# A change to a kernel

A Trainium2 kernel in Tile. Each change is traced through the code before it is run; then its result is given, and at the end why.

## The inputs

From the reference program:

~~~python
D_MODEL = 1024
BATCH = 1
SEQ = 128
DEPTH = 2
DEC_BATCH = 1
DEC_SEQ = 512
PAST_LEN = 128
GRID_W = 64
N_EVEN = (DEPTH + 1) // 2
N_ODD = DEPTH // 2
ADA_CHUNKS = 6
EPS = 1e-6
D_S5 = D_MODEL // 2
S5_GROUP_CH = 16
S5_GROUPS = D_S5 // S5_GROUP_CH
S5_STATE = 64
S5_MIN_DECAY = 1e-4
S5_DT_MIN = 1e-3
S5_DT_MAX = 1e-1
D_NA = D_MODEL // 2
NA_HEAD_DIM = 64
NA_HEADS = D_NA // NA_HEAD_DIM
NA_WIN_ROWS = 8
NA_WIN_COLS = 16
D_INNER = 2 * D_MODEL
SSD_HEAD_DIM = 64
SSD_HEADS = D_INNER // SSD_HEAD_DIM
SSD_GROUPS = 4
SSD_HEADS_PER_GROUP = SSD_HEADS // SSD_GROUPS
SSD_STATE = 128
SSD_CHUNK = 128
SSD_CONV = 5
SSD_DT_MIN = 1e-3
SSD_DT_MAX = 1e-1
SSD_CONV_DIM = D_INNER + 2 * SSD_GROUPS * SSD_STATE
SSD_IN_DIM = D_INNER + SSD_CONV_DIM + 2 * SSD_HEADS
D_FF = -(-(8 * D_MODEL) // (3 * 256)) * 256
kernel_name = 'hybrid_s5_natten_ssd_prefix_diffusion_step'
_first_inputs = setup_inputs
_narrow_inputs = setup_inputs
~~~

The reference program's inputs, by name, type and shape:

~~~text
x_prompt: float32 [1, 128, 1024]
x_sample: float32 [1, 512, 1024]
cache_na_k: float32 [1, 1, 8, 128, 64]
cache_na_v: float32 [1, 1, 8, 128, 64]
state_s5_re: float32 [1, 1, 2, 32, 64]
state_s5_im: float32 [1, 1, 2, 32, 64]
state_ssd: float32 [1, 1, 2, 32, 64, 128]
c: float32 [1, 1024]
c_ctx: float32 [1024]
norm_mix_g: float32 [2, 1024]
norm_ffn_g: float32 [2, 1024]
ada_w: float32 [2, 1024, 6144]
ada_b: float32 [2, 6144]
ffn_w_gate: float32 [2, 1024, 2816]
ffn_w_up: float32 [2, 1024, 2816]
ffn_w_down: float32 [2, 2816, 1024]
ev_w_in: float32 [1, 1024, 2048]
ev_w_out: float32 [1, 1024, 1024]
s5_a_re: float32 [1, 2, 32, 64]
s5_a_im: float32 [1, 2, 32, 64]
s5_log_dt: float32 [1, 2, 32]
s5_b_re: float32 [1, 2, 32, 64, 16]
s5_b_im: float32 [1, 2, 32, 64, 16]
s5_c_re: float32 [1, 2, 32, 16, 64]
s5_c_im: float32 [1, 2, 32, 16, 64]
s5_d: float32 [1, 512]
s5_w_glu: float32 [1, 512, 512]
na_rpb: float32 [1, 8, 15, 31]
od_w_in: float32 [1, 1024, 5184]
od_conv_w: float32 [1, 5, 3072]
od_conv_b: float32 [1, 3072]
ssd_a_log: float32 [1, 2, 32]
ssd_dt_bias: float32 [1, 2, 32]
ssd_d: float32 [1, 32]
ssd_norm_g: float32 [1, 2048]
od_w_out: float32 [1, 2048, 1024]
final_norm_g: float32 [1024]
~~~

## The kernel

This version passes the check below. Parts that the changes do not touch are left out, as marked.

~~~python
import numpy as np
from contextlib import ExitStack, contextmanager
from itertools import chain, islice
import concourse.bass as bass
import concourse.tile as tile
from concourse import mybir
F32 = mybir.dt.float32
F32R = mybir.dt.float32r
BF16 = mybir.dt.bfloat16
AF = mybir.ActivationFunctionType
OP = mybir.AluOpType
PSUM = bass.MemoryType.PSUM
DRAM = bass.MemoryType.DRAM
NS, NP = 512, 128
T = NS + NP
G = T + 4
GH = G // 2
TH = T // 2
PG = NS + 4
SEGS = ((0, NS, 0), (NS, T, PG))
EPS = 1e-6
NFF = 22
FF_PARTS = ((0, 8), (8, 15), (15, 22))
BLK = 2592
NBLK, NBIG = 12, 2
ADA_EARLY = 6
NEG = -1e30
VECS = [("norm_mix_g", 16), ("norm_ffn_g", 16), ("final_norm_g", 8), ("ada_b", 96),
        ("od_conv_w", 120), ("od_conv_b", 24), ("ssd_norm_g", 16)]
VOFF = {}
# ... lines 31 to 34 left out
VW = _o
def fmajor(a):
    a = np.asarray(a)
    return np.ascontiguousarray(a.reshape(-1, a.shape[-1] // 128, 128).transpose(2, 0, 1).reshape(128, -1))
def slabs(w):
    k, m = w.shape
    return np.ascontiguousarray(w.reshape(k // 128, 128, m // 128, 128).transpose(2, 1, 0, 3).reshape(m // 128, 128, k))
def neighbourhood_bias(rpb):
    out = np.zeros((8, 128, 896), np.float32)
    qc, qr = np.divmod(np.arange(128), 8)
    for q0, k0, nk, at in ((0, 0, 24, 0), (16, 8, 32, 320), (48, 40, 24, 704)):
        kc, kr = np.divmod(np.arange(nk * 8), 8)
        w, r = (qc + q0)[:, None], qr[:, None]
        c, s = (kc + k0)[None], kr[None]
        start = np.clip(w - 8, 0, 48)
        ok = (c >= start) & (c < start + 16)
        v = rpb[:, s - r + 7, np.clip(c - w, -15, 15) + 15]
        out[:, :, at:at + nk * 8] = np.where(ok[None], v, np.float32(NEG))
    return out
# ... lines 54 to 107 left out
class Kernel:
    def __init__(self, tc, I, O, ctx):
        self.tc, self.nc, self.I, self.O = tc, tc.nc, I, O
        nc = self.nc
        pool = lambda name, bufs, **kw: ctx.enter_context(tc.tile_pool(name=name, bufs=bufs, **kw))
# ... lines 113 to 119 left out
        self.ident = c.tile([128, 128], F32, name="ident")
        self.vecs = c.tile([128, VW], F32, name="vecs")
        self.ones = c.tile([128, 1], F32, name="ones")
        nc.vector.memset(self.ones, 1.0)
        self.eps = c.tile([128, 1], F32, name="eps")
        nc.vector.memset(self.eps, EPS)
        self.mod = [c.tile([128, 48, 2], F32, name=f"mod{l}") for l in range(2)]
        self.rext = c.tile([128, G], F32, name="rext")
    def blk(self, name, shape, dtype=F32):
        return self.arena.tile([128] + list(shape), dtype, name=name, tag="blk")
    def big(self, name, shape, dtype=F32):
        return self.arena.tile([128] + list(shape), dtype, name=name, tag="big", bufs=NBIG)
    def blks(self, name, n, shape, dtype=F32):
        return [self.blk(f"{name}{i}", shape, dtype) for i in range(n)]
    def psum(self):
        return self.pm.tile([128, 512], F32, name="pm")
    @contextmanager
    def behind(self, *engines):
        last = {}
        for i in self.nc.cur_bb.bb.instructions:
            last[i.engine] = i
        with ExitStack() as es:
            for e in engines:
                es.enter_context(self.tc.issue_after(last[e.engine]))
            yield
    def load_consts(self):
        self.nc.sync.dma_start(self.ident, self.I["ident"])
        self.nc.sync.dma_start(self.vecs, self.I["vecs"])
        self.condf = self.const.tile([128, 8, 2], F32, name="condf")
        self.nc.sync.dma_start(self.condf, self.I["cond_f"])
        self.nc.scalar.activation(self.condf, self.condf, AF.Silu)
        self.s5s = self.blk("s5s", [40, 64])
        self.nc.sync.dma_start(self.s5s[:, 0:3], self.I["s5p"])
        self.sgn = self.const.tile([128, 2], F32, name="s5sgn")
        self.nc.sync.dma_start(self.sgn, self.I["sgn"])
    def vec(self, name):
        o, w = VOFF[name]
        return self.vecs[:, o:o + w]
    def tt(self, e, o, a, b, op):
        e.tensor_tensor(o, a, b, op=op)
        return o
    def split(self, hi, lo, x):
        self.nc.scalar.activation(hi, x, AF.Copy)
        self.nc.vector.tensor_tensor(lo, x, hi.bitcast(F32), op=OP.subtract)
    def load_cond(self):
        nc = self.nc
        self.condr = self.blk("condr", [BLK])[:1]
        nc.sync.dma_start(self.condr[:, :2048], self.I["cond"])
        nc.vector.memset(self.condr[:, 2048:2176], 1.0)
    def spread_cond(self):
        nc = self.nc
        self.cond = self.blk("cond", [2, 1024])
        cond = self.cond.rearrange("p s n -> p (s n)")
        for i in range(4):
            ps = self.psum()
            nc.tensor.matmul(ps, self.condr[:, 2048:2176], self.condr[:, i * 512:i * 512 + 512], start=True, stop=True)
            nc.scalar.activation(cond[:, i * 512:i * 512 + 512], ps, AF.Silu)
    def ada_stage(self):
        nc, I = self.nc, self.I
        slot = lambda n: self.wpool.tile([128, 8, 128], F32, name=n, **({"bufs": 2} if n == "wraw" else {})).rearrange("p k m -> p (k m)")
# ... lines 180 to 191 left out
        for j in range(4):
            nc.sync.dma_start(large[:, j], I["ada_w"][j])
            self.shw.append(large[:, j])
        self.shk = []
        for i, b in enumerate((large[:, 4], slot("whi"), slot("wlo"), slot("wraw"))):
            b = b.rearrange("p (k n) -> p k n", k=2)
            nc.sync.dma_start(b, I["ada_sh"][2 * i:2 * i + 2].rearrange("k p n -> p k n"))
            self.shk += [b[:, 0], b[:, 1]]
    def ada_rows(self, w, at):
        nc = self.nc
        n = w[0].shape[-1] // 512
        acc = self.mm.tile([128, 2, 512], F32, name="acc")
        ps = [acc[:, h] for h in range(n)]
        for k in range(8):
            for h in range(n):
                nc.tensor.matmul(ps[h][:2], self.condf[:, k], w[k][:, h * 512:h * 512 + 512], start=k == 0, stop=k == 7)
            yield
        row = self.blk("adar", [1024])[:2]
        for h in range(n):
            nc.scalar.activation(row[:, h * 512:h * 512 + 512], ps[h][:2], AF.Copy)
        pt = self.psum()
        for j in range(4 * n):
            nc.tensor.transpose(pt[:, 2 * j:2 * j + 2], row[:, j * 128:j * 128 + 128], self.ident[:2, :2])
        b = self.vec("ada_b")[:, at:at + 4 * n]
        nc.vector.tensor_tensor(self.mod[0][:, at:at + 4 * n], pt[:, :8 * n].rearrange("p (k s) -> p k s", s=2),
                                b[:, :, None].to_broadcast([128, 4 * n, 2]), op=OP.add)
        yield
    def ada_tile(self, layer, j, w, junk=None):
        nc = self.nc
        for s in range(2):
            if junk is None:
                junk = self.small.tile([128, 512], F32, name="junk", bufs=1).bitcast(BF16)
            nc.vector.tensor_tensor_reduce(out=junk, in0=w, in1=self.cond[:, s], scale=1.0, scalar=0.0,
                                           op0=OP.mult, op1=OP.add, accum_out=self.mod[layer][:, j, s:s + 1])
    def ada(self, layer, tiles):
        nc = self.nc
        for j in tiles:
            w = self.adar[:, self.adai % 5]
            self.adai += 1
            nc.sync.dma_start(w, self.I["ada_w"][layer * 48 + j - 12])
            self.ada_tile(layer, j, w)
            if j < 24 and layer == 0:
                self.ada_bias(0, j, j + 1)
            elif j % 8 == 7:
                self.ada_bias(layer, j - 7, j + 1)
    def ada_bias(self, layer, q, r, eng=None):
        b = self.vec("ada_b")[:, layer * 48 + q:layer * 48 + r]
        m = self.mod[layer][:, q:r]
        self.tt(eng or self.nc.vector, m, m, b[:, :, None].to_broadcast([128, r - q, 2]), OP.add)
    def load_w(self, src, nk, mw=128):
        raw = self.raw_w(src, nk, mw)
        return self.split_w(raw, nk, mw)
    def raw_w(self, src, nk, mw=128):
        raw = self.wpool.tile([128, 8, 128], F32, name="wraw", bufs=2)
        self.nc.sync.dma_start(raw[:, :nk, :mw], src.rearrange("p (k m) -> p k m", m=mw))
        return raw
    def split_w(self, raw, nk, mw=128):
        hi = self.wpool.tile([128, 8, 128], F32R, name="whi")
        lo = self.wpool.tile([128, 8, 128], F32R, name="wlo")
        self.split(hi[:, :nk, :mw], lo[:, :nk, :mw], raw[:, :nk, :mw])
        return hi, lo
    def gemm(self, w, xt, nk, n, mw=128, k0=0, total=None, ps=None):
        nc = self.nc
        total = nk if total is None else total
        if ps is None:
            ps = self.mm.tile([128, 2, 512], F32, name="acc")
        hi, lo = w
        for k in range(nk):
            xh, xl = xt(k0 + k)
            for q, (a, b) in enumerate(((hi, xh), (hi, xl), (lo, xh))):
                for h in range(2):
                    nc.tensor.matmul(ps[:mw, h, :n], a[:, k, :mw], b[:, h * n:(h + 1) * n],
                                     start=k0 + k == 0 and q == 0, stop=k0 + k == total - 1 and q == 2)
        return ps
    def norm_begin(self, layer, gname, shift, scale):
        nc = self.nc
        g = self.vec(gname)[:, layer * 8:layer * 8 + 8]
        m = self.mod[layer]
        self.amul = self.small.tile([128, 8, 2], F32, name="amul")
        nc.vector.scalar_tensor_tensor(self.amul, m[:, scale * 8:scale * 8 + 8], 1.0,
                                       g[:, :, None].to_broadcast([128, 8, 2]), op0=OP.add, op1=OP.mult)
        self.xh = self.blks("xh", 2, [4, G], F32R)
        self.xl = self.blks("xl", 2, [4, G], F32R)
        sh = self.small.tile([128, 8, 4], F32, name="shp")
        nc.vector.memset(sh, 0.0)
        nc.vector.tensor_copy(sh[:, :, :2], m[:, shift * 8:shift * 8 + 8])
        for i in range(2):
            self.split(self.xh[i][:, :, NS:PG], self.xl[i][:, :, NS:PG], sh[:, i * 4:i * 4 + 4])
        self.squares_begin()
    def xt(self, k):
        return self.xh[k // 4][:, k % 4], self.xl[k // 4][:, k % 4]
    def squares_begin(self):
        b = self.blk("ssq", [3, T])
        self.ssq, self.sq = b[:, 0], (b[:, 1], b[:, 2])
    def square(self, k, xk, eng=None):
        nc = self.nc
        if k == 0:
            nc.scalar.activation(self.ssq, xk, AF.Square)
        else:
            sq = self.sq[k % 2]
            nc.scalar.activation(sq, xk, AF.Square)
            self.tt(eng or (nc.vector if k == 7 else nc.gpsimd), self.ssq, self.ssq, sq, OP.add)
    def norm_tile(self, k, xk):
        nc = self.nc
        self.square(k, xk)
        xh, xl = self.xt(k)
        for s, (a, b, d) in enumerate(SEGS):
            sc = self.amul[:, k, s:s + 1]
            oh, ol = xh[:, d:d + b - a], xl[:, d:d + b - a]
            nc.scalar.activation(oh, xk[:, a:b], AF.Copy, scale=sc)
            nc.vector.scalar_tensor_tensor(ol, xk[:, a:b], sc, oh.bitcast(F32), op0=OP.mult, op1=OP.subtract)
    def row_rstd(self, width, chunks):
        nc = self.nc
        n = len(chunks)
        ps = self.psum()
        for i, c in enumerate(chunks):
            nc.tensor.matmul(ps[:, i:i + 1], self.ssq[:, c * 128:(c + 1) * 128], self.ones, start=True, stop=True)
        sd = self.small.tile([128, 5], F32, name="sd")
        nc.scalar.activation(sd[:, :n], ps[:, :n], AF.Sqrt, bias=self.eps, scale=1.0 / width)
        rs = self.small.tile([128, 5], F32, name="rs")
        nc.vector.reciprocal(rs[:, :n], sd[:, :n])
        return rs
    def rstd(self, width, out_s, out_p):
        nc = self.nc
        rs = self.row_rstd(width, range(5))
        pb = self.psum()
        for c in range(4):
            nc.tensor.transpose(pb[:, c * 128:(c + 1) * 128], rs[:, c:c + 1].to_broadcast([128, 128]), self.ident)
        nc.scalar.activation(out_s, pb, AF.Copy)
        pb = self.psum()
        nc.tensor.transpose(pb[:, :128], rs[:, 4:5].to_broadcast([128, 128]), self.ident)
        nc.scalar.activation(out_p, pb[:, :128], AF.Copy)
    def norm_end(self):
        self.rstd(1024, self.rext[:, :NS], self.rext[:, PG:])
    def scaled(self, t, ps):
        self.nc.vector.tensor_tensor(t.rearrange("p (h n) -> p h n", h=2), ps[:, :, :GH],
                                     self.rext.rearrange("p (h n) -> p h n", h=2), op=OP.mult)
        return t
    def residual(self, xk, ps, m, gate, part=None):
        nc = self.nc
        if part is not None:
            t = self.rsd[:, m % 2]
            nc.vector.tensor_tensor(t.rearrange("p (h n) -> p h n", h=2), ps[:, :, :TH],
                                    part.rearrange("p (h n) -> p h n", h=2), op=OP.add)
            nc.gpsimd.tensor_tensor(t, t, self.rext2, op=OP.mult)
            for s, (a, b, _) in enumerate(SEGS):
                nc.vector.scalar_tensor_tensor(xk[:, a:b], t[:, a:b], gate[:, m, s:s + 1], xk[:, a:b], op0=OP.mult, op1=OP.add)
            return
        for s, pv, a, b in ((0, ps[:, 0, :TH], 0, TH), (0, ps[:, 1, :NS - TH], TH, NS), (1, ps[:, 1, NS - TH:TH], NS, T)):
            nc.vector.scalar_tensor_tensor(xk[:, a:b], pv, gate[:, m, s:s + 1], xk[:, a:b], op0=OP.mult, op1=OP.add)
    def load_x(self, src=None):
        src = self.I["x"] if src is None else src
        self.x = self.big("x", [8, T])
        for k in range(8):
            self.nc.sync.dma_start(self.x[:, k], src[:, k])
    def xk(self, k):
        return self.x[:, k]
    def ffn(self, layer, fill=None, after=None):
        nc = self.nc
        gate = self.mod[layer][:, 40:48]
        for f0, f1 in FF_PARTS:
            nf = f1 - f0
            hh = self.blks("hh", 2, [4, T], F32R)
            hl = self.blks("hl", 2, [4, T], F32R)
            ht = lambda k: (hh[k // 4][:, k % 4], hl[k // 4][:, k % 4])
            for f in range(f0, f1):
                if fill:
                    fill(f)
                wg = self.load_w(self.I["ffn_w_gate"][layer * NFF + f], 8)
                pg = self.gemm(wg, self.xt, 8, GH)
                wu = self.load_w(self.I["ffn_w_up"][layer * NFF + f], 8)
                pu = self.gemm(wu, self.xt, 8, GH)
                wk = self.blk("ffw", [BLK])
                tg = self.scaled(wk[:, :G], pg)
                tu = self.scaled(wk[:, G:2 * G], pu)
                sg, hd = wk[:, 2 * G:2 * G + T], wk[:, 2 * G + T:2 * G + 2 * T]
                for s, (a, b, d) in enumerate(SEGS):
                    nc.scalar.activation(sg[:, a:b], tg[:, d:d + b - a], AF.Silu, bias=tg[:, NS + s:NS + s + 1])
                    nc.vector.scalar_tensor_tensor(hd[:, a:b], tu[:, d:d + b - a], tu[:, NS + s:NS + s + 1],
                                                   sg[:, a:b], op0=OP.add, op1=OP.mult)
                self.split(*ht(f - f0), hd)
            last = f1 == NFF
            if last and after is None:
                self.ffn_end(layer, f0, nf, ht)
                return
            if last:
                after[0]()
            for m in range(8):
                wd = self.load_w(self.I["ffn_w_down"][layer * 8 + m][:, f0 * 128:f1 * 128], nf)
                pd = self.gemm(wd, ht, nf, TH)
                self.residual(self.xk(m), pd, m, gate)
                if last:
                    after[1](m, self.xk(m))
            if last:
                after[2]()
    def ffn_end(self, layer, f0, nf, ht):
        nc = self.nc
        gate, g = self.mod[layer][:, 40:48], self.vec("final_norm_g")
        self.squares_begin()
        ws = []
        for a, b in ((0, 384), (384, T)):
            n = b - a
            for m in range(8):
                if len(ws) == m:
                    raw = self.raw_w(self.I["ffn_w_down"][layer * 8 + m][:, f0 * 128:(f0 + nf) * 128], nf)
                    if m < 5:
                        t = self.blk("wd", [2, nf, 128], F32R)
                        ws.append((t[:, 0], t[:, 1]))
                        self.split(t[:, 0], t[:, 1], raw[:, :nf])
                    else:
                        ws.append(self.split_w(raw, nf))
                hi, lo = ws[m]
                ps = self.mm.tile([128, 2, 512], F32, name="acc")[:, 0]
                for k in range(nf):
                    xh, xl = ht(k)
                    for q, (w, x) in enumerate(((hi, xh), (hi, xl), (lo, xh))):
                        nc.tensor.matmul(ps[:, :n], w[:, k], x[:, a:b], start=k == 0 and q == 0, stop=k == nf - 1 and q == 2)
                for s, (c, d, _) in enumerate(SEGS):
                    c, d = max(a, c), min(b, d)
                    if c < d:
                        x = self.x[:, m, c:d]
                        nc.vector.scalar_tensor_tensor(x, ps[:, c - a:d - a], gate[:, m, s:s + 1], x, op0=OP.mult, op1=OP.add)
                x, acc, sq = self.x[:, m, a:b], self.ssq[:, a:b], self.sq[m % 2][:, a:b]
                nc.scalar.activation(sq if m else acc, x, AF.Square)
                if m:
                    self.tt(nc.vector if m == 7 else nc.gpsimd, acc, acc, sq, OP.add)
            rs = self.row_rstd(1024, range(a // 128, b // 128))
            pb = self.psum()
            for c in range(n // 128):
                nc.tensor.transpose(pb[:, c * 128:(c + 1) * 128], rs[:, c:c + 1].to_broadcast([128, 128]), self.ident)
            for i in range(0, 8, 2):
                y = self.blk("yfin", [2, n])
                for j in range(2):
                    nc.vector.scalar_tensor_tensor(y[:, j], self.x[:, i + j, a:b], g[:, i + j:i + j + 1], pb[:, :n], op0=OP.mult, op1=OP.mult)
                nc.sync.dma_start(self.O["y"][:, i:i + 2, a:b], y)
    def ssd_dt(self, ps):
        nc, v = self.nc, self.nc.vector
        b = self.blk("dtf", [BLK])
        t = b[:64, :G]
        v.tensor_tensor(t.rearrange("p (h n) -> p h n", h=2), ps[:64, :, :GH],
                        self.rext[:64].rearrange("p (h n) -> p h n", h=2), op=OP.mult)
        par = self.small.tile([64, 4], F32, name="dtp", bufs=1)
        nc.sync.dma_start(par[:, :2], self.I["dtp"])
        nc.scalar.activation(par[:, 2:3], par[:, 1:2], AF.Exp)
        v.tensor_scalar(par[:, 3:4], par[:, 2:3], -1.0, None, op0=OP.mult)
        bs = self.small.tile([64, 2], F32, name="dtb", bufs=1)
        v.tensor_scalar(bs, t[:, NS:NS + 2], par[:, 0:1], None, op0=OP.add)
        x = b[:64, G:G + T]
        e = b[:64, G + T:G + 2 * T]
        q = b[:64, :T]
        for s, (a, c, d) in enumerate(SEGS):
            v.tensor_scalar(x[:, a:c], t[:, d:d + c - a], bs[:, s:s + 1], None, op0=OP.add)
        v.scalar_tensor_tensor(e, x, -1.0, x, op0=OP.mult, op1=OP.max)
        nc.scalar.activation(e, e, AF.Exp, scale=-1.0)
        v.tensor_scalar(q, e, 2.0, None, op0=OP.add)
        v.reciprocal(q, q)
        v.tensor_tensor(e, e, q, op=OP.mult)
        v.tensor_tensor(q, e, e, op=OP.mult)
        h = b[:64, G + 2 * T:G + 3 * T]
        v.tensor_scalar(h, q, 1.0 / 15, None, op0=OP.mult)
        for n in (13, 11, 9, 7, 5, 3):
            v.scalar_tensor_tensor(h, h, 1.0 / n, q, op0=OP.add, op1=OP.mult)
        v.scalar_tensor_tensor(h, h, 1.0, e, op0=OP.add, op1=OP.mult)
        v.tensor_scalar(x, x, 0.0, None, op0=OP.max)
        v.scalar_tensor_tensor(x, h, 2.0, x, op0=OP.mult, op1=OP.add)
        v.tensor_scalar(x, x, 1e-30, None, op0=OP.max)
        da = h
        v.tensor_scalar(da, x, par[:, 3:4], None, op0=OP.mult)
        tok = self.blk("dtk", [8, 2, 5, 32])
        dt, dat, cs, ecs, dec, wst, lnr, tmp = (tok[:, i] for i in range(8))
        self.dt, self.ecs, self.dec, self.wst = dt, ecs, dec, wst
        for src, dst in ((x, dt), (da, dat)):
            ps = self.psum()
            for c in range(5):
                nc.tensor.transpose(ps[:, c * 64:c * 64 + 64], src[:, c * 128:c * 128 + 128], self.ident[:64, :64])
            nc.scalar.activation(dst, ps[:, :320].rearrange("p (c d h) -> p d c h", c=5, d=2), AF.Copy)
        tri = self.blk("tri", [3, 128])
        nc.sync.dma_start(tri, self.I["tri"])
        ps = self.psum()
        for d in range(2):
            nc.tensor.matmul(ps[:, d * 160:d * 160 + 160], tri[:, d], dat[:, d].rearrange("p c h -> p (c h)"), start=True, stop=True)
        pc = ps[:, :320].rearrange("p (d c h) -> p d c h", d=2, c=5)
        nc.scalar.activation(cs, pc, AF.Copy)
        nc.scalar.activation(ecs, pc, AF.Exp)
        ps = self.psum()
        nc.tensor.matmul(ps[:, :320], tri[:, 2], dat.rearrange("p d c h -> p (d c h)"), start=True, stop=True)
        pt = ps[:, :320].rearrange("p (d c h) -> p d c h", d=2, c=5)
        nc.scalar.activation(dec, pt, AF.Exp)
        v.tensor_tensor(tmp, pt, cs, op=OP.subtract)
        nc.scalar.activation(tmp, tmp, AF.Exp)
        v.tensor_tensor(wst, tmp, dt, op=OP.mult)
        nc.scalar.activation(lnr, dt, AF.Ln)
        v.tensor_scalar(tmp[:, 0], cs[:, 0], -1.0, None, op0=OP.mult)
        v.tensor_tensor(tmp[:, 1], lnr[:, 1], lnr[:, 0], op=OP.subtract)
        v.tensor_tensor(tmp[:, 1], tmp[:, 1], cs[:, 1], op=OP.subtract)
        M = self.blk("dtm", [2, 4, 10, 4, 8], F32R)
        one = self.ones[:, :, None].to_broadcast([128, 5, 8])
        for i, src in enumerate((tmp, cs)):
            for d in range(2):
                for g in range(4):
                    o = lambda k: M[:, i, g, d::2, k]
                    sv = src[:, d, :, g * 8:g * 8 + 8]
                    self.split(o(2 * i), o(2 * i + 1), sv)
                    for k in (2, 3) if i == 0 else (0, 1):
                        nc.gpsimd.tensor_copy(o(k), one)
        self.M = M
    def in_gemm(self, m):
        return self.gemm(self.load_w(self.I["od_w_in"][m], 8), self.xt, 8, GH)
    def conv(self, ps, wi, out=None):
        nc = self.nc
        self.cvi ^= 1
        cb, acc = self.cv[:, self.cvi, :648], self.cv[:, self.cvi, 648:648 + G]
        self.scaled(acc, ps)
        for s, (a, b, d) in enumerate(SEGS):
            nc.scalar.activation(cb[:, 2 + d:2 + d + b - a], acc[:, d:d + b - a], AF.Identity, bias=acc[:, NS + s:NS + s + 1])
        cw, bias = self.vec("od_conv_w"), self.vec("od_conv_b")
        nc.scalar.activation(acc, cb[:, 0:G], AF.Copy, scale=cw[:, wi:wi + 1])
        for k in range(1, 5):
            nc.vector.scalar_tensor_tensor(acc, cb[:, k:k + G], cw[:, k * 24 + wi:k * 24 + wi + 1], acc, op0=OP.mult, op1=OP.add)
        out = acc if out is None else out
        nc.scalar.activation(out, acc, AF.Silu, bias=bias[:, wi:wi + 1])
        return out
    @staticmethod
    def at(z, c):
        return z[:, c * 128:c * 128 + 128] if c < 4 else z[:, PG:G]
    def to_tokens(self, src, dst):
        nc = self.nc
        ps = self.psum()
        for c in range(4):
            nc.tensor.transpose(ps[:, c * 128:c * 128 + 128], self.at(src, c), self.ident)
        nc.scalar.activation(dst[:, :4], ps.rearrange("p (c n) -> p c n", c=4), AF.Copy)
        ps = self.psum()
        nc.tensor.transpose(ps[:, :128], self.at(src, 4), self.ident)
        nc.scalar.activation(dst[:, 4], ps[:, :128], AF.Copy)
    def ssd_in(self, g):
        bc = self.blk("ssdbc", [BLK])
        BT, CT = bc[:, :G], bc[:, G:2 * G]
        Bt = bc[:, 2 * G:2 * G + T].rearrange("p (c n) -> p c n", c=5)
        X = self.ssx[:, g % 2]
        self.gin[g] = BT, CT, Bt, X
        late = None
        for i in range(6):
            ps = self.in_gemm(32 + g if i == 0 else 36 + g if i == 1 else 14 + 4 * g + i)
            if late:
                self.to_tokens(*late)
            if i == 0:
                late = self.conv(ps, 16 + g, BT), Bt
            elif i == 1:
                self.conv(ps, 20 + g, CT)
                late = None
            else:
                late = self.conv(ps, 4 * g + i - 2), X[:, :, (i - 2) * 128:(i - 1) * 128]
            yield
        self.to_tokens(*late)
        yield
    def ssd_z(self, g):
        nc = self.nc
        self.z = z = self.blk("ssdz", [4, T])
        for j in range(4):
            ps = self.in_gemm(4 * g + j)
            self.cvi ^= 1
            t = self.scaled(self.cv[:, self.cvi, 648:648 + G], ps)
            for s, (a, b, d) in enumerate(SEGS):
                nc.scalar.activation(z[:, j, a:b], t[:, d:d + b - a], AF.Silu, bias=t[:, NS + s:NS + s + 1])
            yield
    def ssd_group(self, g):
        nc = self.nc
        BT, CT, Bt, X = self.gin[g]
        hg = slice(g * 8, g * 8 + 8)
        at = self.at
        h8 = lambda q: q.rearrange("p (h c) -> p h c", h=8)
        per_head = lambda q, d, c: q[:, d, c, hg, None].to_broadcast([128, 8, 64])
        S = self.blk("ssds", [5, 512])
        Sf = S[:, 4]
        nc.sync.dma_start(S[:, 3], self.I["ssd_h0"][1, g])
        nc.sync.dma_start(Sf, self.I["ssd_h0"][0, g])
        def chunk_state(c, d, xw):
            self.tt(nc.gpsimd, h8(xw), h8(X[:, c]), per_head(self.wst, d, c), OP.mult)
            ps = self.psum()
            nc.tensor.matmul(ps, Bt[:, c], xw, start=True, stop=True)
            return ps
        wk = None
        for c in (3, 2, 1):
            wk = self.work()
            ps = chunk_state(c, 1, wk[:, 2])
            self.tt(nc.gpsimd, h8(S[:, c - 1]), h8(S[:, c]), per_head(self.dec, 1, c), OP.mult)
            self.tt(nc.vector, S[:, c - 1], S[:, c - 1], ps, OP.add)
            yield
        wk = self.work()
        for d in range(2):
            ps = chunk_state(4, d, wk[:, d])
            nc.scalar.activation(wk[:, 2 + d], ps, AF.Copy)
            nc.sync.dma_start(self.O["ssd"][d, g], wk[:, 2 + d])
        yield
        held = {}
        def maps(st):
            n = 128 if st < 2 else 64
            cd = slice(st * 4, st * 4 + n // 32)
            LH = self.small.tile([128, 128], F32R, name="ssdl", bufs=2)
            ps = self.psum()
            nc.tensor.transpose(ps[:n, :128], self.M[:, 0, g, cd].rearrange("p a k h -> p (a k h)").bitcast(F32), self.ident)
            nc.scalar.activation(LH[:n], ps[:n, :128], AF.Copy)
            if st % 2 == 0:
                held["RR"] = self.blk("ssdr", [2, 8, 128], F32R)
            RH = held["RR"][:, st % 2]
            ps = self.psum()
            nc.tensor.transpose(ps[:n, :128], self.M[:, 1, g, cd].rearrange("p a k h -> p (a k h)").bitcast(F32), self.ident)
            nc.vector.tensor_tensor(RH[:n], ps[:n, None, :128].to_broadcast([n, 8, 128]),
                                    self.hm[:n, :, None].to_broadcast([n, 8, 128]), op=OP.mult)
            held[st] = LH, RH
        def front(c):
            if c % 2 == 0:
                maps(c // 2)
            LH, RH = held[c // 2]
            wk = self.work()
            E = wk[:, 0:2].rearrange("p a (h l) -> p (a h) l", h=4)
            cbs = self.small.tile([128, 128], F32, name="ssdcb")
            ps = self.psum()
            nc.tensor.matmul(ps[:, :128], at(BT, c), at(CT, c), start=True, stop=True)
            nc.scalar.activation(cbs, ps[:, :128], AF.Copy)
            for hf in range(2):
                pd = []
                for d in range(2):
                    r = slice(32 * (2 * (c % 2) + d), 32 * (2 * (c % 2) + d) + 32)
                    ps = self.psum()
                    nc.tensor.matmul(ps, LH[r], RH[r, hf * 4:hf * 4 + 4].rearrange("p h l -> p (h l)"), start=True, stop=True)
                    pd.append(ps.rearrange("p (h l) -> p h l", h=4))
                Eh = E[:, hf * 4:hf * 4 + 4]
                nc.scalar.activation(Eh, pd[0], AF.Copy)
                nc.vector.copy_predicated(Eh, self.below[:, None].to_broadcast([128, 4, 128]), pd[1])
                nc.scalar.activation(Eh, Eh, AF.Exp)
                for h in range(4 * hf, 4 * hf + 4):
                    nc.vector.scalar_tensor_tensor(E[:, h], E[:, h], self.dt[:, 0, c, g * 8 + h:g * 8 + h + 1], cbs,
                                                   op0=OP.mult, op1=OP.mult)
            sc = self.small.tile([128, 9], F32, name="ssdsc")
            jk = self.small.tile([128, 128], F32, name="ssdjk", bufs=1)
# ... lines 628 to 667 left out
    def work(self):
        self.swi ^= 1
        return self.ssw[:, self.swi]
    @staticmethod
    def weave(main, *fill):
        fill = [f for f in fill if f is not None]
        for _ in main:
            while fill:
                try:
                    next(fill[0])
                    break
                except StopIteration:
                    fill.pop(0)
        for f in fill:
            for _ in f:
                pass
    @staticmethod
    def weave2(main, *fill):
        for i, _ in enumerate(main):
            for f, n in fill:
                for _ in range(n):
                    next(f, None)
    def scaled_y(self, g, kh, kl):
        nc = self.nc
        gn = self.vec("ssd_norm_g")
        for j in range(4):
            k = 4 * g + j
            y = self.ysb[k % 2]
            nc.sync.dma_start(y, self.yd[g][:, j])
            self.square(k, y)
            nc.scalar.activation(kh[:, j], y, AF.Copy, scale=gn[:, k:k + 1])
            nc.vector.scalar_tensor_tensor(kl[:, j], y, gn[:, k:k + 1], kh[:, j].bitcast(F32), op0=OP.mult, op1=OP.subtract)
            yield
# ... lines 701 to 717 left out
    def yt(self, k):
        a, b = self.kt[k // 4]
        return a[:, k % 4], b[:, k % 4]
    def odd_mixer(self):
        nc = self.nc
        self.yd = self.dram.tile([4, 128, 4, T], F32, name="yd")
        self.dskip = self.small.tile([128, 32], F32, name="dskip", bufs=1)
        nc.sync.dma_start(self.dskip, self.I["ssd_d"])
        self.hm = self.small.tile([128, 8], F32, name="hm", bufs=1)
        nc.sync.dma_start(self.hm, self.I["headmask"])
        below = self.small.tile([128, 128], F32, name="below", bufs=1)
# ... lines 729 to 748 left out
    def s5_params(self):
# ... lines 750 to 757 left out
        def t():
            ring[0] += 1
            return s1[:, 9 + ring[0] % 31]
        def keep():
            pin[0] += 1
            return s1[:, pin[0] - 1]
        def op(kind, a, b_, o=None):
            return self.tt(v, t() if o is None else o, a, b_, kind)
# ... lines 766 to 768 left out
        def ts(a, c0, o0, c1, o1, o=None):
            o = t() if o is None else o
            v.tensor_scalar(o, a, c0, c1, op0=o0, op1=o1)
            return o
        def st(a, c0, o0, b_, o1, o=None):
            o = t() if o is None else o
            v.scalar_tensor_tensor(o, a, c0, b_, op0=o0, op1=o1)
            return o
        A, M = OP.add, OP.mult
# ... lines 778 to 837 left out
        self.co = self.const.tile([128, 2, 2, 2, 32], F32, name="s5co")
# ... lines 839 to 850 left out
    def s5_input_maps(self, b):
# ... lines 852 to 861 left out
        E = t2.rearrange("p g s c -> p g (s c)")
# ... lines 863 to 868 left out
    def s5_output_begin(self):
        nc = self.nc
        self.fd = self.dram.tile([64, 128, 144], F32, name="fd")
        self.kd = self.dram.tile([32, 32, 240], F32, name="kd")
        self.dsk = dsk = self.small.tile([128, 8], F32, name="s5dsk", bufs=1)
        nc.sync.dma_start(dsk, self.I["s5d"])
        self.dm = dm = self.small.tile([128, 16], F32, name="s5dm", bufs=1)
        nc.sync.dma_start(dm, self.I["dmask"])
# ... lines 877 to 910 left out
    def s5_chunks(self, uT):
        nc = self.nc
        u = self.blk("s5u", [32, 81])
        for hf in range(2):
            U = self.blk("s5U", [16, 8, 16])
# ... lines 916 to 933 left out
    def s5_inject(self, early):
        nc = self.nc
        self.X = [None, None]
        for d in (1, 0):
            X = self.big(f"s5x{d}", [2, 82, 32])
            o = 1 - d
            for b in range(4):
                E = early.pop(0) if early else self.s5_input_maps(d * 4 + b)
# ... lines 942 to 981 left out
    def s5_out(self):
        nc = self.nc
        Y = [x[:, 1].rearrange("p c g -> p (c g)")[:, :2048].rearrange("p (t g c) -> p t g c", t=4, g=32) for x in self.X]
# ... lines 985 to 987 left out
        for b in range(4):
            Tt = self.wpool.tile([128, 8, 128], F32, name="wraw", bufs=2)
# ... lines 990 to 992 left out
            F = [self.wpool.tile([128, 8, 128], F32, name=n) for n in ("whi", "wlo")]
# ... lines 994 to 1043 left out
    def mixer_input(self):
# ... lines 1045 to 1056 left out
        am = self.small.tile([128, 8, 2], F32, name="amul")
# ... lines 1058 to 1078 left out
    def mixer_gemm(self, m, w=None):
        w = self.load_w(self.I["ev_w_in"][m], 8) if w is None else w
        return self.gemm(w, self.xt, 8, TH)
# ... lines 1082 to 1098 left out
    def qkv_back(self, p):
        b = self.blk("qkvb", [3, T])
        self.nc.sync.dma_start(b, self.qd[p])
        self.qkvt[p] = [b[:, n] for n in range(3)]
    def ada_fill(self):
        nc = self.nc
        slot = lambda n: self.wpool.tile([128, 8, 128], F32, name=("whi", "wlo")[n % 2]).rearrange("p k m -> p (k m)")
        for j in range(24 + ADA_EARLY, 40):
            w = slot(j)
            nc.sync.dma_start(w, self.I["ada_w"][j - 12])
            with self.behind(nc.vector):
                self.ada_tile(0, j, w, self.junk2)
            yield
        self.ada_bias(0, 24, 40)
    def load_bias(self, p):
        self.rpb[p] = bb = self.blk("rpb", [BLK])
        self.nc.sync.dma_start(bb[:, :1792].rearrange("p (h x) -> p h x", h=2),
                               self.I["rpb"][2 * p:2 * p + 2].rearrange("h p x -> p h x"))
    def attention(self, p):
# ... lines 1118 to 1123 left out
        V = bb[:, 1792:2560].rearrange("p (i c) -> p i c", i=6)
# ... lines 1125 to 1133 left out
        stat = self.small.tile([128, 2, 2, 5], F32, name="stat")
        C = "ctx"
# ... lines 1136 to 1140 left out
        rc = self.small.tile([128, 2, 5], F32, name="rc")
        pvs = self.mm.tile([128, 2, 512], F32, name="acc")
# ... lines 1143 to 1171 left out
        def outer(h, i):
            hs = slice(64 * h, 64 * h + 64)
            chunks, pT = plan[i][4], attb[:, 1, (5 * h + i) % 3]
            pv = pvs[hs, i // 4, i % 4 * 128:i % 4 * 128 + 128]
            for c, (a, w, vi) in enumerate(chunks):
                lhs = self.ctx_v[:, p * 128 + 64 * h:p * 128 + 64 * h + 64] if vi == C else V[:w, vi, hs]
                nc.tensor.matmul(pv, lhs, pT[:w, c * 128:c * 128 + 128], start=c == 0, stop=c == len(chunks) - 1)
# ... lines 1179 to 1193 left out
    def even_mixer(self):
# ... lines 1195 to 1203 left out
        self.qd = self.dram.tile([3, 128, 3, T], F32, name="qd")
        self.cd = cd = self.dram.tile([128, 2, 1024], F32, name="cd")
# ... lines 1206 to 1220 left out
        mt = self.small.tile([128, 512], F32, name="mt", tag="junk", bufs=1)
# ... lines 1222 to 1274 left out
def build(tc, I, O):
    with ExitStack() as ctx:
        K = Kernel(tc, I, O, ctx)
# ... lines 1278 to 1299 left out
        xd = K.dram.tile([128, 8, T], F32, name="xd")
        def keep(m, xk):
            K.norm_tile(m, xk)
            nc.sync.dma_start(xd[:, m], xk)
        def fill(f):
            a = [min(q, 8) * 12 // 8 + max(q - 8, 0) * 36 // 14 for q in (f, f + 1)]
            with K.behind(nc.vector):
                if f < 8:
                    K.ada(0, range(40 + f, 41 + f))
                K.ada(1, range(*a))
# ... lines 1310 to 1323 left out
_OUTS = (("y", (128, 8, T)), ("cache", (2, 4, 128, 128)), ("s5", (2, 128, 32)), ("ssd", (2, 4, 128, 512)))
def kernel(**inputs):
# ... lines 1326 to 1329 left out
    I = {k: nc.dram_tensor(f"in_{k}", v.shape, mybir.dt.from_np(v.dtype), kind="ExternalInput").ap() for k, v in arrays.items()}
    O = {k: nc.dram_tensor(f"out_{k}", s, F32, kind="ExternalOutput").ap() for k, s in _OUTS}
# ... lines 1332 to 1342 left out
~~~

## The check

Each version is built for the chip and then run in the instruction-level simulator with its race detector on. The run must end, and the outputs must be finite and agree with the reference within bounds. A version can fail by a data race, a semaphore race, a deadlock, NaN or inf, wrong values, a read of memory that it has not written, or a refusal by the build. The simulator fills memory that was never written with NaN and refuses most reads of bytes that still belong to an earlier tile. Tile gives a tile its slot at its first write; tiles of one tag take their slots in the order in which the code first writes them, while other ready work may be reordered; a deadlock over slots is found when the kernel is built.

## Change 1, to the kernel above

~~~diff
--- before.py
+++ after.py
@@ -389,7 +389,7 @@
         gate, g = self.mod[layer][:, 40:48], self.vec("final_norm_g")
         self.squares_begin()
         ws = []
-        for a, b in ((0, 384), (384, T)):
+        for a, b in ((0, 320), (320, T)):
             n = b - a
             for m in range(8):
                 if len(ws) == m:
~~~

### Trace

1. The diff has one hunk, in `ffn_end`. The column split `((0, 384), (384, T))` becomes `((0, 320), (320, T))`, with T = 640. It touches `n`, the widths of the `acc` PSUM slices, the slices of `self.x`, `self.ssq` and `self.sq`, the chunk range given to `row_rstd`, the count of transposes into `pb`, the `pb[:, :n]` read, the `yfin` tile shape, and the output columns of `O["y"]`. No pool tag, engine or semaphore is named in it.

2. Widths. Before, n was 384 and then 256; now it is 320 and 320. The output `ps[:, :n]` is 320 fp32 = 1280 bytes, inside one 2 KiB bank. `x[:, a:b]` on `hh`/`hl` tiles of `[4, T]` stays within 640 columns for both passes. The flags `start=k == 0 and q == 0` and `stop=k == nf - 1 and q == 2` open and close one group per tile, and nothing there depends on n. This closes for the matmuls.

3. Does the residual step still cover each segment once? SEGS is (0, 512) and (512, 640).
 Pass 1, a = 0, b = 320: s = 0 gives c = 0, d = 320; s = 1 gives c = 512, d = 320, refused by `if c < d`.
 Pass 2, a = 320, b = 640: s = 0 gives 320..512, so `ps[:, 0:192]`; s = 1 gives 512..640, so `ps[:, 192:320]`.
 Every column is added once, with the right gate. It closes by those indices.

4. The squares: `acc = self.ssq[:, a:b]`. For m = 0 the activation writes it directly; for m = 1..7 `sq` is written and added. After pass 1 columns 0..319 of `ssq` are complete, and after pass 2 columns 320..639. Nothing unwritten is read here.

5. `row_rstd(1024, range(a // 128, b // 128))` in pass 1: 0 // 128 = 0 and 320 // 128 = 2, so the chunks are 0 and 1. The matmuls read `ssq[:, 0:128]` and `ssq[:, 128:256]`, both written. `ps[:, 0:2]` is filled, `sd[:, :2]` and `rs[:, :2]` follow. Columns 256..319 get no statistic in this pass. The original split had 384 // 128 = 3, a whole number of chunks; 320 is two and a half.

6. Who fills `pb` in pass 1? `for c in range(n // 128)` gives 320 // 128 = 2 trips: c = 0 writes `pb[:, 0:128]`, c = 1 writes `pb[:, 128:256]`. Then `scalar_tensor_tensor(y[:, j], self.x[:, i + j, a:b], g[...], pb[:, :n], ...)` reads `pb[:, 0:320]`. Question: does anything write `pb[:, 256:320]`? `pb = self.psum()` is a fresh `[128, 512]` tile named "pm", and the only printed writes to it are the two transposes. A transpose addresses only its output columns. The Trainium skill's PSUM page says the bytes of a zero region that TensorE does not write keep their old data, so nothing clears columns 256..319 either.

7. What those 64 columns hold: the `pm` slots were used earlier by full-width tiles, such as the 512-column `pb` in `rstd`, so the bytes belong to an earlier tile of that tag or were never written at all. In either case the first VectorE instruction for `yfin`, i = 0 and j = 0, reads 64 columns that its own tile never received. The operand shapes agree (320 against 320) and the slice is inside the 512-column tile, so no shape mismatch stands in the way at build.

8. Pass 2, for completeness: 320 // 128 = 2 and 640 // 128 = 5, so the chunks are 2, 3, 4. `rs` has three columns for tokens 256..639. Only two transposes run, placing chunks 2 and 3 at `pb[:, 0:256]`, while the read starts at token 320. Columns 0..255 of `pb` are therefore 64 tokens out of step, chunk 4 is never spread, and `pb[:, 256:320]` is again unwritten. Finite values there would be wrong, but this comes after pass 1's read.

9. Space and output: `yfin` is `[2, 320]` in the `blk` tag, 2560 bytes per partition, smaller than the former 3072. The DMA to `O["y"][:, i:i + 2, a:b]` has matching 320-column shapes. No space or shape fault.

10. Weighing. Step 6 is certain on every schedule: 320 columns are read where 256 were written. The misaligned statistics of step 8 come later. The likely first failure is the simulator refusing that read of stale PSUM bytes in pass 1.

Verdict before the run: it reads memory that it has not written, or goes out of bounds (chance of passing: 2 in 100).

### Result

The version read memory that it had not written, or went out of bounds.

~~~text
RuntimeError: Attempt to read data for psum tensor pm_17339 (id: 680) accessed memory that's potentially conflicting with
  - pm_12601 (line 135, 
~~~

## Trying a fix

Step 6 found this fault: `pm_17339` (id 680) is likely `pb`, its unwritten columns 256 to 319 still belonging to the earlier `pm_12601`, to which line 135 belongs; the message is cut there. Chunks of 64 divide 320 exactly and cure step 8's misalignment too.

~~~diff
--- before.py
+++ after.py
@@ -301,14 +301,14 @@
             nc.scalar.activation(oh, xk[:, a:b], AF.Copy, scale=sc)
             nc.vector.scalar_tensor_tensor(ol, xk[:, a:b], sc, oh.bitcast(F32), op0=OP.mult, op1=OP.subtract)
-    def row_rstd(self, width, chunks):
+    def row_rstd(self, width, chunks, cw=128):
         nc = self.nc
         n = len(chunks)
         ps = self.psum()
         for i, c in enumerate(chunks):
-            nc.tensor.matmul(ps[:, i:i + 1], self.ssq[:, c * 128:(c + 1) * 128], self.ones, start=True, stop=True)
+            nc.tensor.matmul(ps[:cw, i:i + 1], self.ssq[:, c * cw:(c + 1) * cw], self.ones, start=True, stop=True)
         sd = self.small.tile([128, 5], F32, name="sd")
-        nc.scalar.activation(sd[:, :n], ps[:, :n], AF.Sqrt, bias=self.eps, scale=1.0 / width)
+        nc.scalar.activation(sd[:cw, :n], ps[:cw, :n], AF.Sqrt, bias=self.eps[:cw], scale=1.0 / width)
         rs = self.small.tile([128, 5], F32, name="rs")
-        nc.vector.reciprocal(rs[:, :n], sd[:, :n])
+        nc.vector.reciprocal(rs[:cw, :n], sd[:cw, :n])
         return rs
     def rstd(self, width, out_s, out_p):
@@ -416,8 +416,8 @@
                 if m:
                     self.tt(nc.vector if m == 7 else nc.gpsimd, acc, acc, sq, OP.add)
-            rs = self.row_rstd(1024, range(a // 128, b // 128))
+            rs = self.row_rstd(1024, range(a // 64, b // 64), 64)
             pb = self.psum()
-            for c in range(n // 128):
-                nc.tensor.transpose(pb[:, c * 128:(c + 1) * 128], rs[:, c:c + 1].to_broadcast([128, 128]), self.ident)
+            for c in range(n // 64):
+                nc.tensor.transpose(pb[:, c * 64:(c + 1) * 64], rs[:64, c:c + 1].to_broadcast([64, 128]), self.ident[:64, :64])
             for i in range(0, 8, 2):
                 y = self.blk("yfin", [2, n])
~~~

Chunks 0 to 4 and then 5 to 9 cover tokens 0 to 639. Five columns fill `sd` and `rs` exactly, and five transposes fill `pb[:, 0:320]` in token order. Only 64 partitions are written and read for the statistics. Other callers keep the default of 128. The transpose form with `self.ident[:64, :64]` already stands in `ssd_dt`. The remaining risk is an ordering fault in the second pass that the first refusal hid. Chance of passing: 92 in 100.

The patched version passed the check.

The run confirms that whole 64-column chunks remove the refusal, and it shows no second fault; the patched version was not run on a chip. The patch cures the fault and keeps the 320/320 split. It gives up wide statistics: ten matmuls that each write 64 partitions and ten transposes, against five of each before the change. The other printed caller, `rstd`, covers 640 in five chunks of 128 and needs no mending.

## Why change 1 failed

The rule comes from the code: `pb` is filled in whole chunks but read over all `n` columns through `pb[:, :n]`, and the chunk indices come from `a` and `b` by floor division, so `a` and `b` must both be multiples of the chunk width. Before the change 384 and 640 were multiples of 128, which protected both passes.

The output on a chip would be wrong too (not run). The last 64 columns of `y` in each pass would be scaled by stale values, and the first 256 columns of pass 2 by another token's statistic.

The trace in hindsight. The forecast was right, and steps 5 and 6 decided it. The result settles step 7's doubt in favour of an earlier tile's bytes. The second fault, in step 8, recounts correctly, though the failing run stopped before it could show. The patched version does not have it: 320 // 64 = 5 starts pass 2 at its own first token, and all five chunks are spread. The verdict rested on no left-out lines.

To carry over. When a split point of a column range changes, check every `// 128` that derives a chunk count or chunk index from it against the slices that use the full width: a remainder leaves columns unwritten or shifted.
